# A change to a kernel

A Trainium2 kernel in raw Bass. Each change is traced through the code before it is run; then its result is given, and at the end why.

## The inputs

From the reference program:

~~~python
D_MODEL = 1024
BATCH = 1
SEQ = 512
DEPTH = 1
CHUNK = 64
CONV_W = D_MODEL
CONV_A_K = 3
LRU_W = D_MODEL
LRU_HEADS = 8
LRU_BW = LRU_W // LRU_HEADS
CONV_B_K = 4
LRU_C = 8.0
D_FF = 4 * D_MODEL
N_MOD = 6
N_IN = 3 * CONV_W + 2 * LRU_W + 2 * D_MODEL
EPS = 1e-6
SPLITS = (CONV_W, 2 * CONV_W, 3 * CONV_W, 3 * CONV_W + LRU_W,
          3 * CONV_W + 2 * LRU_W, 3 * CONV_W + 2 * LRU_W + D_MODEL)
kernel_name = "hybrid_shortconv_rglru_sandwich_adaln"
_drawn_inputs = setup_inputs
def setup_inputs(seed: int = 0) -> dict:
    key = jax.random.key(seed)
    ks = jax.random.split(key, 24)
    L, D = DEPTH, D_MODEL
    f32 = jnp.float32
    def nrm(k, shape, scale):
        return jax.random.normal(k, shape, f32) * scale
    u = jax.random.uniform(ks[15], (L, LRU_W), f32, 0.9, 0.999)
    return {
        "x": nrm(ks[0], (BATCH, SEQ, D), 1.0),
        "c": nrm(ks[1], (BATCH, D), 1.0),
        "w_mod": nrm(ks[2], (L, D, N_MOD * D), 0.5 * D ** -0.5),
        "b_mod": nrm(ks[3], (L, N_MOD * D), 0.02),
        "g_pre_mix": 1.0 + nrm(ks[4], (L, D), 0.02),
        "g_post_mix": 1.0 + nrm(ks[5], (L, D), 0.02),
        "w_in": nrm(ks[6], (L, D, N_IN), D ** -0.5),
        "conv_a_w": nrm(ks[7], (L, CONV_A_K, CONV_W), CONV_A_K ** -0.5),
        "conv_a_b": nrm(ks[8], (L, CONV_W), 0.02),
        "w_a_out": nrm(ks[9], (L, CONV_W, D), CONV_W ** -0.5),
        "conv_b_w": nrm(ks[10], (L, CONV_B_K, LRU_W), CONV_B_K ** -0.5),
        "conv_b_b": nrm(ks[11], (L, LRU_W), 0.02),
        "w_gate_r": nrm(ks[12], (L, LRU_HEADS, LRU_BW, LRU_BW), LRU_BW ** -0.5),
        "b_gate_r": nrm(ks[13], (L, LRU_W), 0.02),
        "w_gate_i": nrm(ks[14], (L, LRU_HEADS, LRU_BW, LRU_BW), LRU_BW ** -0.5),
        "b_gate_i": nrm(ks[16], (L, LRU_W), 0.02),
        "lru_lambda": jnp.log(u) - jnp.log1p(-u),
        "w_b_out": nrm(ks[17], (L, LRU_W, D), LRU_W ** -0.5),
        "w_o": nrm(ks[18], (L, D, D), D ** -0.5),
        "g_pre_mlp": 1.0 + nrm(ks[19], (L, D), 0.02),
        "g_post_mlp": 1.0 + nrm(ks[20], (L, D), 0.02),
        "w_mlp_up": nrm(ks[21], (L, D, D_FF), D ** -0.5),
        "w_mlp_down": nrm(ks[22], (L, D_FF, D), D_FF ** -0.5),
    }
def setup_inputs(seed=0):
    import zlib
    import numpy as np
    out = dict(_drawn_inputs(seed))
    spreads = {}
    factors = {'g_pre_mix': 5.911,
     'g_post_mix': 8.0,
     'conv_a_b': 64.0,
     'conv_b_b': 64.0,
     'b_gate_r': 200.0,
     'b_gate_i': 200.0,
     'g_pre_mlp': 28.139,
     'g_post_mlp': 104.964}
    for name, (base, spread) in spreads.items():
        noise = np.random.default_rng([zlib.crc32(name.encode()), seed]).standard_normal(out[name].shape)
        drawn = base * np.exp(spread * noise) if base else spread * noise
        out[name] = __import__('jax').numpy.asarray(drawn.astype(out[name].dtype))
    for name, factor in factors.items():
        out[name] = (out[name] * factor).astype(out[name].dtype)
    return out
~~~

## The kernel

This version passes the check below. Parts that the changes do not touch are left out, as marked.

~~~python
import concourse.bass as bass
from concourse import mybir
from contextlib import ExitStack
def hybrid_layer_kernel(nc, x, c, w_mod, b_mod, g_pre_mix, g_post_mix, w_in, conv_a_w, conv_a_b,
                        w_a_out, conv_b_w, conv_b_b, w_gate_r, b_gate_r, w_gate_i, b_gate_i,
                        lru_lambda, w_b_out, w_o, g_pre_mlp, g_post_mlp, w_mlp_up, w_mlp_down, out):
    f32 = mybir.dt.float32
    f32r = mybir.dt.float32r
    ALU = mybir.AluOpType
    ACT = mybir.ActivationFunctionType
    AX = mybir.AxisListType
    ds = bass.ds
    P = 128
    SEQ, D = x.shape[1], x.shape[2]
    NB = D // P
    TB = SEQ // P
    FB = w_mlp_up.shape[2] // P
    HALF = D // 2
    KA, KB = conv_a_w.shape[1], conv_b_w.shape[1]
    EPS = 1e-6
    LRU_C = 8.0
    RING = 4
    U_GATE, U_BOUT, U_WO, U_UP = 4 * NB, 8 * NB, 9 * NB, 10 * NB
    U_DOWN = U_UP + FB
    w_in_v = w_in[0].rearrange("(k p) n -> p k n", p=P)
    w_a_v = w_a_out[0].rearrange("(k p) n -> p k n", p=P)
    w_b_v = w_b_out[0].rearrange("(k p) n -> p k n", p=P)
    w_o_v = w_o[0].rearrange("(k p) n -> p k n", p=P)
    w_up_v = w_mlp_up[0].rearrange("(k p) n -> p k n", p=P)
    w_dn_v = w_mlp_down[0].rearrange("(k p) n -> p k n", p=P)
# ... lines 31 to 33 left out
    COL_B, COL_C, COL_V, COL_XB, COL_G, COL_UA, COL_UB = [j * D for j in range(7)]
    ctx = ExitStack()
    with ctx:
        def sem(name):
            return ctx.enter_context(nc.semaphore(name))
        def sb(name, shape, dt=f32):
            return ctx.enter_context(nc.sbuf_tensor(name, shape, dt))
# ... lines 41 to 54 left out
        KIB = 1024
        ROW = SEQ * 4
# ... lines 57 to 60 left out
        arena = ctx.enter_context(nc.sbuf_tensor("arena", [P, arena_bytes // 4], f32))
        O_XS, O_HT, O_YA, O_YB, O_RING, O_RAW, O_HM, O_MB, O_MR, O_GS = [
            base + KIB * k for k in (0, 16, 48, 80, 112, 144, 160, 176, 192, 200)]
        def at(name, shape, off, dt=f32):
            return nc.alloc_sbuf_tensor_at(name, shape, dt, offset=off)
# ... lines 66 to 75 left out
        hid = at("hid", [P, FB, SEQ], O_HT)
        yb_hi = at("yb_hi", [P, NB, SEQ], O_YB, f32r)
        yb_lo = at("yb_lo", [P, NB, SEQ], O_YB + 16 * KIB, f32r)
        h2_hi = at("h2_hi", [P, NB, SEQ], O_YB, f32r)
        h2_lo = at("h2_lo", [P, NB, SEQ], O_YB + 16 * KIB, f32r)
        w_hi = at("w_hi", [P, RING, D], O_RING, f32r)
        w_lo = at("w_lo", [P, RING, D], O_RING + 16 * KIB, f32r)
        raw = at("raw", [P, RING, D], O_RAW)
# ... lines 84 to 112 left out
        h2f = at("h2f", [P, NB, P], O_HM + 8 * KIB)
        junk = at("junk", [P, D], O_HM + 12 * KIB)
        junk0 = at("junk0", [P, D], O_GS)
        relu_t = at("relu_t", [P, 2, SEQ], O_GS)
        hd_hi = at("hd_hi", [P, RING, SEQ], O_HM, f32r)
        hd_lo = at("hd_lo", [P, RING, SEQ], O_HM + 8 * KIB, f32r)
        y2 = at("y2", [P, D], O_MR)
        junk2 = at("junk2", [P, D], O_GS)
        ps = ctx.enter_context(nc.psum_tensor("ps", [P, 8, HALF], f32))
        B_R, B_I, B_T0, B_T1 = 4, 5, 6, 7
        C_GX, C_GM, C_AW, C_AB, C_BW = 0, NB, 2 * NB, (2 + KA) * NB, (3 + KA) * NB
        C_BB = C_BW + KB * NB
        C_BR, C_BI, C_LAM = C_BB + NB, C_BB + 2 * NB, C_BB + 3 * NB
        C_BS, C_BC = C_LAM + NB, C_LAM + 2 * NB
        NCOL = C_BC + NB
# ... lines 128 to 156 left out
        loads_begun = sem("loads_begun")
# ... lines 158 to 181 left out
        w_hi_ready = sem("w_hi_ready")
        w_lo_ready = sem("w_lo_ready")
        unit_done = sem("unit_done")
# ... lines 185 to 223 left out
        gm_ready = sem("gm_ready")
# ... lines 225 to 241 left out
        h2_hi_ready = sem("h2_hi_ready")
        h2_lo_ready = sem("h2_lo_ready")
        relu_ready = sem("relu_ready")
        hid_ready = sem("hid_ready")
        hd_hi_ready = sem("hd_hi_ready")
        hd_lo_ready = sem("hd_lo_ready")
        z_done = sem("z_done")
# ... lines 249 to 253 left out
        raw_in = [raw_in0, raw_in1, raw_in2, raw_in3]
        xr_in = [xr_in0, xr_in1, xr_in2, xr_in3]
        mod0_in = [mod0_in0, mod0_in1, mod0_in2]
        modraw_in = [modraw_in0, modraw_in1]
        SP_STEPS = 16
        WO_ORDER = [0, 1, RING, 2, RING + 1, 3, RING + 2, RING + 3]
        def wo_count(k):
            return split_count(U_WO) + WO_ORDER.index(k)
        def split_count(u):
            return u - RING + 1
        def wait(eng, semaphore, count):
            if not isinstance(count, int) or count > 0:
                eng.wait_ge(semaphore, count)
        def mm3(dst, l_hi, l_lo, r_hi, r_lo, first, last):
            nc.tensor.matmul(dst, l_hi, r_hi, start=first, stop=False)
            nc.tensor.matmul(dst, l_hi, r_lo, start=False, stop=False)
            return nc.tensor.matmul(dst, l_lo, r_hi, start=False, stop=last)
        def load_vectors(eng, some, semaphore):
            for off, rows in some:
                eng.dma_start(vrows[off:off + rows.shape[0], :], rows).then_inc(semaphore, 16)
        block = ctx.enter_context(nc.Block())
        @block.sync
        def _(sp_eng):
            def load_unit(u, slot, src):
                wait(sp_eng, w_lo_ready, split_count(u - RING))
                sp_eng.sem_inc(loads_begun, 1)
                dst = raw[:, slot, :]
                if len(src.shape) == 3:
                    dst = dst.rearrange("p (k n) -> p k n", k=NB)
                sp_eng.dma_start(dst, src).then_inc(raw_in[slot], 16)
            def load_gates(n):
                wait(sp_eng, g_lo_ready, n)
                sp_eng.dma_start(graw[:, 0, :], w_gate_r[0, ds(n, 1)].rearrange("a p j -> p (a j)")).then_inc(graw_in, 16)
                sp_eng.dma_start(graw[:, 1, :], w_gate_i[0, ds(n, 1)].rearrange("a p j -> p (a j)")).then_inc(graw_in, 16)
            def load_mod0(i):
                wait(sp_eng, mod0_acc, NB // 2 * (i - M0_BUFS + 1))
                ks = slice(i % 2 * NB // 2, (i % 2 + 1) * NB // 2)
                for a in range(2):
                    col = a * D + i // 2 * 2 * P
                    sp_eng.dma_start(mod0_raw[:, i % M0_BUFS, :, a, :],
                                     w_mod_v[:, ks, col:col + 2 * P]).then_inc(mod0_in[i % M0_BUFS], 16)
            def load_first_units(ks, semaphore):
                for j, col in enumerate((COL_XB, COL_C, COL_V, COL_B)):
                    sp_eng.dma_start(raw0[:, j, :].rearrange("p (k n) -> p k n", k=NB)[:, ks, :],
                                     w_in_v[:, ks, col:col + P]).then_inc(semaphore, 16)
# ... lines 299 to 329 left out
            def mod_and_next(n, nxt, nxt_cols):
                for j, (view, col) in enumerate(nxt_cols):
                    wait(sp_eng, mod_acc, 8 * n + 2 * j - 2)
                    sp_eng.sem_inc(loads_begun, 1)
                    sp_eng.dma_start(modraw[:, j % 2, :, :],
                                     w_mod_v[:, 2 * j:2 * j + 2, ds(2 * D + n * HALF, HALF)]).then_inc(modraw_in[j % 2], 16)
                    load_unit(U_GATE + 4 * n + 4 + j, j, view[:, :, ds(col + nxt * P, P)])
# ... lines 337 to 343 left out
            sp_eng.dma_start(g_bc[:, 0, :], g_post_mix[0:1, :].to_broadcast([P, D])).then_inc(gbc_in, 16)
            sp_eng.dma_start(g_bc[:, 1, :], g_post_mlp[0:1, :].to_broadcast([P, D])).then_inc(gbc_in, 16)
            for k in range(NB):
                if k >= RING:
                    sp_eng.wait_ge(w_lo_ready, wo_count(k - RING))
                load_unit(U_WO + k, k % RING, w_o_v[:, k, :])
            sp_eng.wait_ge(m_f32, NB)
            for t in range(TB):
                sp_eng.dma_start(xs[:, t, :], x_v[:, t, :]).then_inc(xr_in[t], 16)
            with sp_eng.Fori(0, FB // RING) as q:
                for j in range(RING):
                    load_unit(U_UP + RING * q + j, j, w_up_v[:, :, ds((RING * q + j) * P, P)])
            with sp_eng.Fori(0, FB // RING) as q:
                for j in range(RING):
                    load_unit(U_DOWN + RING * q + j, j, w_dn_v[:, ds(RING * q + j, 1), :].rearrange("p a n -> p (a n)"))
            for t in range(TB):
                for h in range(2):
                    sp_eng.wait_ge(z_out, 2 * t + h + 1)
                    sp_eng.dma_start(out_v[:, t, h * HALF:(h + 1) * HALF],
                                     xs[:, t, h * HALF:(h + 1) * HALF]).then_inc(out_done, 16)
# ... lines 364 to 391 left out
        def _(act):
            A = nc.scalar.activation
            def split_hi(u, slot, u_free=None):
                if u_free is None:
                    u_free = 0 if isinstance(u, int) and u < 2 * RING else u - RING + 1
                wait(act, unit_done, u_free)
                act.wait_ge(raw_in[slot], 16 * (u // RING))
                A(w_hi[:, slot, :], raw[:, slot, :], ACT.Copy).then_inc(w_hi_ready, 1)
# ... lines 400 to 412 left out
            def first_units_hi(q):
                cs = slice(2 * q * P, 2 * (q + 1) * P)
                A(w0_hi[:, :, cs], raw0[:, :, cs], ACT.Copy).then_inc(w0_hi_ready, 1)
# ... lines 416 to 438 left out
            def split_gates(n):
                wait(act, gates_done, n)
                act.wait_ge(graw_in, 32 * (n + 1))
                A(g_hi[:, :, :], graw[:, :, :], ACT.Copy).then_inc(g_hi_ready, 1)
# ... lines 443 to 451 left out
            def recurrence_root(n):
                act.wait_ge(q2_ready, n + 1)
                A(q_t[:, :], q_t[:, :], ACT.Sqrt).then_inc(mult_ready, 1)
# ... lines 455 to 498 left out
            def mod_hi(n, hi):
                A(hi[:, :], modb[:, ds(n * HALF, HALF)], ACT.Copy).then_inc(mod_hi_ready, 1)
            def mod_columns(n):
                A(modb[:, ds(n * HALF, HALF)], ps[:, B_T0, :], ACT.Copy).then_inc(mod_copied, 1)
# ... lines 503 to 535 left out
            def w_o_hi(k):
                j = k % RING
                if k >= RING:
                    act.wait_ge(unit_done, U_BOUT + k + 1)
                act.wait_ge(raw_in[j], 16 * ((U_WO + k) // RING))
                A((wo2_hi if k < RING else w_hi)[:, j, :], raw[:, j, :], ACT.Copy).then_inc(w_hi_ready, 1)
# ... lines 542 to 566 left out
            def up_split_hi(j):
                split_hi(U_UP + j, j, U_WO + j + 1)
            for t in range(TB):
# ... lines 570 to 583 left out
                act.wait_ge(xn2_tr, t + 1)
                wait(act, h2_lo_ready, 2 * t)
                for k in range(NB // 2):
                    A(h2f[:, k, :], ps[:, B_R + 2 * (t % 2), k * P:(k + 1) * P], ACT.Identity,
                      scale=s_mlp[:, k:k + 1], bias=mcol[:, NB + k:NB + k + 1]).then_inc(h2_f32, 1)
                for part, semaphore in enumerate((h2_f32, h2_f32_dve)):
                    act.wait_ge(semaphore, NB // 2 * (t + 1))
                    ks = slice(part * NB // 2, (part + 1) * NB // 2)
                    A(h2_hi[:, ks, t * P:(t + 1) * P], h2f[:, ks, :], ACT.Copy).then_inc(h2_hi_ready, 1)
            def up(n, j):
                act.wait_ge(unit_done, U_UP + n + 1)
                wait(act, hid_ready, n - 1)
                A(relu_t[:, j % 2, :], ps[:, j, :], ACT.Relu).then_inc(relu_ready, 1)
                split_hi(U_UP + n + RING, j)
            def hidden_hi(n, j):
                if not isinstance(n, int):
                    act.wait_ge(unit_done, U_DOWN + n - RING + 1)
                act.wait_ge(hid_ready, n + 1)
                A(hd_hi[:, ds(j, 1), :], hid[:, ds(n, 1), :], ACT.Copy).then_inc(hd_hi_ready, 1)
            for n in range(2):
                up(n, n)
            with act.Fori(0, FB // RING - 1) as q:
                for j in range(RING):
                    up(RING * q + j + 2, (j + 2) % RING)
            for j in range(RING):
                hidden_hi(j, j)
            for n in range(FB - 2, FB):
                up(n, n % RING)
            with act.Fori(0, FB // RING - 1) as q:
                for j in range(RING):
                    hidden_hi(RING * q + j + RING, j)
# ... lines 615 to 628 left out
        def _(dve):
            V = nc.vector
            def f(t):
                return t.bitcast(f32)
            def split_lo(u, slot):
                dve.wait_ge(w_hi_ready, split_count(u))
                V.tensor_tensor(w_lo[:, slot, :], raw[:, slot, :], f(w_hi[:, slot, :]), ALU.subtract).then_inc(w_lo_ready, 1)
# ... lines 636 to 693 left out
            def evacuate(banks):
                for k in banks:
                    V.tensor_copy(xnt[:, k, :], ps[:, k, :]).then_inc(xnt_ready_dve, 1)
# ... lines 697 to 721 left out
            def diagonal_product(src, count):
                wait(dve, diag_step, 2 * count)
                V.tensor_tensor(picked, src.rearrange("p (b j) -> p b j", j=P),
                                ident[:, None, :].to_broadcast([P, HALF // P, P]), ALU.mult).then_inc(diag_step, 1)
            def diagonal_sum(dst, count):
                dve.wait_ge(diag_step, 2 * count + 1)
                V.tensor_reduce(dst, picked, AX.X, ALU.add).then_inc(diag_step, 1)
            def recurrence_gates(n):
                dve.wait_ge(i_ready, n + 1)
                V.tensor_tensor(i_t[:, :], i_t[:, :], xc[:, :], ALU.mult).then_inc(ix_ready, 1)
                dve.wait_ge(q_ready, n + 1)
                V.scalar_tensor_tensor(q_t[:, :], q_t[:, :], 1.0, t_t[:, :], ALU.add, ALU.mult).then_inc(q2_ready, 1)
            def recurrence_scan(n):
                dve.wait_ge(mult_ready, n + 1)
                dve.wait_ge(ix_ready, n + 1)
                V.tensor_tensor(i_t[:, :], i_t[:, :], q_t[:, :], ALU.mult).then_inc(bx_ready, 1)
                dve.wait_ge(bx_ready, n + 1)
                V.tensor_tensor_scan(hm[:, ds(n, 1), :].rearrange("p a n -> p (a n)"), a_t[:, :], i_t[:, :], 0.0, ALU.mult, ALU.add).then_inc(scan_ready, 1)
# ... lines 740 to 789 left out
            def mod_lo(n, hi):
                dve.wait_ge(mod_hi_ready, n + 1)
                V.tensor_tensor(modb_lo[:, ds(n * HALF, HALF)], modb[:, ds(n * HALF, HALF)], f(hi[:, :]),
                                ALU.subtract).then_inc(mod_lo_ready, 1)
# ... lines 794 to 822 left out
            def w_o_lo(k):
                j = k % RING
                dve.wait_ge(w_hi_ready, wo_count(k))
                hi, lo = (wo2_hi, wo2_lo) if k < RING else (w_hi, w_lo)
                V.tensor_tensor(lo[:, j, :], raw[:, j, :], f(hi[:, j, :]), ALU.subtract).then_inc(w_lo_ready, 1)
            for n in range(NB):
# ... lines 829 to 849 left out
                dve.wait_ge(m_hi_ready, n + 1)
                V.tensor_tensor(m_lo[:, n, :], hm[:, n, :], f(m_hi[:, n, :]), ALU.subtract).then_inc(m_lo_ready, 1)
                if n < RING:
                    split_lo(U_BOUT + n + RING, n)
            w_o_lo(NB - 1)
            dve.wait_ge(gm_ready, 1)
            dve.wait_ge(m_lo_ready, NB)
            for t in range(TB):
                for h in range(2):
# ... lines 859 to 873 left out
                dve.wait_ge(x1_rstd, t + 1)
                wait(dve, xn2_tr, t)
                V.tensor_scalar(xn2[:, :], xs[:, t, :], stat[:, 15:16], None, ALU.mult).then_inc(xn2_ready, 1)
                if t == TB - 2:
                    split_lo(U_UP + 1, 1)
                    split_lo(U_UP + 2, 2)
                dve.wait_ge(xn2_tr, t + 1)
                wait(dve, h2_lo_ready, 2 * t)
                for k in range(NB // 2, NB):
                    V.tensor_scalar(h2f[:, k, :], ps[:, B_I + 2 * (t % 2), (k - NB // 2) * P:(k - NB // 2 + 1) * P],
                                    s_mlp[:, k:k + 1], mcol[:, NB + k:NB + k + 1], ALU.mult, ALU.add).then_inc(h2_f32_dve, 1)
                for part in range(2):
                    dve.wait_ge(h2_hi_ready, 2 * t + part + 1)
                    ks = slice(part * NB // 2, (part + 1) * NB // 2)
                    V.tensor_tensor(h2_lo[:, ks, t * P:(t + 1) * P], h2f[:, ks, :], f(h2_hi[:, ks, t * P:(t + 1) * P]),
                                    ALU.subtract).then_inc(h2_lo_ready, 1)
            V.tensor_tensor(modb[:, 3 * D:4 * D], modb[:, 3 * D:4 * D], g_bc[:, 1, :], ALU.mult).then_inc(gm_ready, 1)
            def up(n, j):
                dve.wait_ge(relu_ready, n + 1)
                r = relu_t[:, j % 2:j % 2 + 1, :]
                V.tensor_tensor(hid[:, ds(n, 1), :], r, r, ALU.mult).then_inc(hid_ready, 1)
                split_lo(U_UP + n + RING, j)
            def hidden_lo(n, j):
                dve.wait_ge(hd_hi_ready, n + 1)
                V.tensor_tensor(hd_lo[:, ds(j, 1), :], hid[:, ds(n, 1), :], f(hd_hi[:, ds(j, 1), :]),
                                ALU.subtract).then_inc(hd_lo_ready, 1)
            for n in range(2):
                up(n, n)
            with dve.Fori(0, FB // RING - 1) as q:
                for j in range(RING):
                    up(RING * q + j + 2, (j + 2) % RING)
            for j in range(RING):
                hidden_lo(j, j)
            for n in range(FB - 2, FB):
                up(n, n % RING)
            with dve.Fori(0, FB // RING - 1) as q:
                for j in range(RING):
                    hidden_lo(RING * q + j + RING, j)
                    split_lo(U_DOWN + RING * q + j + RING, j)
            dve.wait_ge(gm_ready, 2)
            for t in range(TB):
                for h in range(2):
# ... lines 916 to 929 left out
        def _(pe):
            def column_unit(u, slot, r_hi, r_lo, bank):
                pe.wait_ge(w_lo_ready, split_count(u))
                for k in range(NB):
                    last = mm3(ps[:, bank, :], w_hi[:, slot, k * P:(k + 1) * P], w_lo[:, slot, k * P:(k + 1) * P],
                               r_hi[:, k, :], r_lo[:, k, :], k == 0, k == NB - 1)
                last.then_inc(unit_done, 1)
# ... lines 937 to 951 left out
            def mod0_columns(p):
                pe.wait_ge(mod0_acc, NB * (p + 1))
                for j in (2 * p, 2 * p + 1):
                    for a in range(2):
                        last = nc.tensor.matmul(ps[:, B_T1, a * NB + j:a * NB + j + 1], mod0[:, a, j * P:(j + 1) * P],
                                                ones[:, 0:1], start=True, stop=True)
                last.then_inc(mod0_sum, 1)
# ... lines 959 to 978 left out
            def gates(n):
                pe.wait_ge(xc_lo_ready, n + 1)
                pe.wait_ge(g_lo_ready, n + 1)
                wait(pe, r_ready, n)
                mm3(ps[:, B_R, :], g_hi[:, 0, :], g_lo[:, 0, :], xc_hi[:, :], xc_lo[:, :], True, True)
                wait(pe, i_ready, n)
                mm3(ps[:, B_I, :], g_hi[:, 1, :], g_lo[:, 1, :], xc_hi[:, :], xc_lo[:, :], True, True).then_inc(gates_done, 1)
# ... lines 986 to 1013 left out
            def mod_columns(n, hi):
                pe.wait_ge(mod_lo_ready, n + 1)
                wait(pe, mod_copied, n)
                nc.tensor.matmul(ps[:, B_T0, :], ones[:, :].bitcast(f32r), hi[:, :], start=True, stop=False)
                nc.tensor.matmul(ps[:, B_T0, :], ones[:, :].bitcast(f32r), modb_lo[:, ds(n * HALF, HALF)], start=False, stop=True).then_inc(mod_sum, 1)
# ... lines 1019 to 1031 left out
            TR_AFTER = 5
            def transposes(t):
                pe.wait_ge(xn2_ready, t + 1)
                if t >= 2:
                    pe.wait_ge(h2_f32, NB // 2 * (t - 1))
                    pe.wait_ge(h2_f32_dve, NB // 2 * (t - 1))
                for k in range(NB):
                    last = nc.tensor.transpose(ps[:, B_R + k // 4 + 2 * (t % 2), (k % 4) * P:(k % 4 + 1) * P],
                                               xn2[:, k * P:(k + 1) * P], ident[:, :])
                last.then_inc(xn2_tr, 1)
            for t in range(TB):
# ... lines 1043 to 1047 left out
                for k in order:
# ... lines 1049 to 1056 left out
                    if t == TB - 1:
                        last.then_inc(unit_done, 1)
                    if t >= 1 and k == order[TR_AFTER]:
                        transposes(t - 1)
                if t < TB - 1:
                    last.then_inc(y_done, 1)
            def up_first(j, tokens, halfway=lambda: None):
                pe.wait_ge(w_lo_ready, split_count(U_UP + j))
                for k in range(NB):
                    if k % (NB // 2) == 0:
                        pe.wait_ge(h2_lo_ready, 2 * (tokens.stop // P) - 1 + k // (NB // 2))
                    last = mm3(ps[:, j, tokens], w_hi[:, j, k * P:(k + 1) * P], w_lo[:, j, k * P:(k + 1) * P],
                               h2_hi[:, k, tokens], h2_lo[:, k, tokens], k == 0, k == NB - 1)
                    if k == NB // 2 - 1:
                        halfway()
                if tokens.start > 0:
                    last.then_inc(unit_done, 1)
            first, second = slice(0, SEQ // 2), slice(SEQ // 2, SEQ)
            up_first(0, first)
            up_first(1, first)
            pe.wait_ge(y_gained, 2 * TB)
            up_first(2, first, lambda: transposes(TB - 1))
            up_first(3, first)
            for j in range(RING):
                up_first(j, second)
            with pe.Fori(1, FB // RING) as q:
                for j in range(RING):
                    pe.wait_ge(relu_ready, RING * (q - 1) + j + 1)
                    column_unit(U_UP + RING * q + j, j, h2_hi, h2_lo, j)
            def down(slot, t, first, last, halves=range(2)):
                for h in halves:
                    cs = slice(h * HALF, (h + 1) * HALF)
                    mm = mm3(ps[:, 2 * t + h, :], hd_hi[:, slot, t * P:(t + 1) * P], hd_lo[:, slot, t * P:(t + 1) * P],
                             w_hi[:, slot, cs], w_lo[:, slot, cs], first, last)
                return mm
            def split_ready(n):
                pe.wait_ge(hd_lo_ready, n + 1)
                pe.wait_ge(w_lo_ready, split_count(U_DOWN + n))
            split_ready(0)
            for t in (2, 3, 0, 1):
                if t == 0:
                    pe.wait_ge(relu_ready, FB)
                mm = down(0, t, True, False)
            mm.then_inc(unit_done, 1)
            for n in range(1, RING):
                split_ready(n)
                for t in range(TB):
                    mm = down(n, t, False, False)
                mm.then_inc(unit_done, 1)
            with pe.Fori(1, FB // RING - 1) as q:
                for j in range(RING):
# ... lines 1108 to 1123 left out
_INS = ['x', 'c', 'w_mod', 'b_mod', 'g_pre_mix', 'g_post_mix', 'w_in', 'conv_a_w', 'conv_a_b',
        'w_a_out', 'conv_b_w', 'conv_b_b', 'w_gate_r', 'b_gate_r', 'w_gate_i', 'b_gate_i',
        'lru_lambda', 'w_b_out', 'w_o', 'g_pre_mlp', 'g_post_mlp', 'w_mlp_up', 'w_mlp_down']
_OUTS = [((1, 512, 1024), 'float32')]
def kernel(**inputs):
# ... lines 1129 to 1134 left out
    for name in _INS:
        a = _np.ascontiguousarray(inputs[name])
        arrays[f"in_{name}_dram"] = a
        args.append(nc.dram_tensor(f"in_{name}_dram", a.shape, _mybir.dt.from_np(a.dtype), kind="ExternalInput").ap())
    for i, (shape, dtype) in enumerate(_OUTS):
        dt = _mybir.dt.from_np(_np.dtype(dtype))
        args.append(nc.dram_tensor(f"out_{i}_dram", shape, dt, kind="ExternalOutput").ap())
# ... lines 1142 to 1145 left out
~~~

## The check

Each version is built for the chip and then run in the instruction-level simulator with its race detector on. The run must end, and the outputs must be finite and agree with the reference within bounds. A version can fail by a data race, a semaphore race, a deadlock, NaN or inf, wrong values, a read of memory that it has not written, or a refusal by the build. The simulator fills memory that was never written with NaN and refuses most reads of bytes that still belong to an earlier tile.

## Change 1, to the kernel above

~~~diff
--- before.py
+++ after.py
@@ -21,7 +21,11 @@
     LRU_C = 8.0
     RING = 4
     U_GATE, U_BOUT, U_WO, U_UP = 4 * NB, 8 * NB, 9 * NB, 10 * NB
-    U_DOWN = U_UP + FB
+    NCONV = RING
+    NPAIR = (FB - NCONV) // 2
+    U_DOWN = U_UP + NCONV
+    QUAD, TOK = NB // 2 * P, SEQ // 2
+    PRODUCTS, SPLITS = 7, 4
     w_in_v = w_in[0].rearrange("(k p) n -> p k n", p=P)
     w_a_v = w_a_out[0].rearrange("(k p) n -> p k n", p=P)
     w_b_v = w_b_out[0].rearrange("(k p) n -> p k n", p=P)
@@ -76,8 +80,8 @@
         hid = at("hid", [P, FB, SEQ], O_HT)
         yb_hi = at("yb_hi", [P, NB, SEQ], O_YB, f32r)
         yb_lo = at("yb_lo", [P, NB, SEQ], O_YB + 16 * KIB, f32r)
-        h2_hi = at("h2_hi", [P, NB, SEQ], O_YB, f32r)
-        h2_lo = at("h2_lo", [P, NB, SEQ], O_YB + 16 * KIB, f32r)
+        h2_hi = at("h2_hi", [P, 2, NB, TOK], O_YB, f32r)
+        h2_lo = at("h2_lo", [P, 2, NB, TOK], O_YB + 16 * KIB, f32r)
         w_hi = at("w_hi", [P, RING, D], O_RING, f32r)
         w_lo = at("w_lo", [P, RING, D], O_RING + 16 * KIB, f32r)
         raw = at("raw", [P, RING, D], O_RAW)
@@ -114,6 +118,21 @@
         junk = at("junk", [P, D], O_HM + 12 * KIB)
         junk0 = at("junk0", [P, D], O_GS)
         relu_t = at("relu_t", [P, 2, SEQ], O_GS)
+        h2v = at("h2v", [P, 2, 2, NB // 2 * TOK], O_YA + 16 * KIB)
+        tx_hi = [at(f"tx_hi{i}", [P, NB // 2, TOK], off, f32r)
+                 for i, off in enumerate((O_HM, O_HM + 4 * KIB, O_MB, O_MB + 8 * KIB))]
+        tx_lo = [at(f"tx_lo{i}", [P, NB // 2, TOK], off, f32r)
+                 for i, off in enumerate((O_HM + 8 * KIB, O_HM + 12 * KIB, O_MB + 4 * KIB, O_MR))]
+        wop_hi = at("wop_hi", [P, PRODUCTS, QUAD], O_RING, f32r)
+        wop_lo = at("wop_lo", [P, PRODUCTS, QUAD], O_RING + 16 * KIB, f32r)
+        up_raw = at("up_raw", [P, 2, 4, QUAD], O_RAW)
+        sums21 = at("sums21", [P, 2, QUAD], O_YB + 8 * KIB)
+        sums34 = at("sums34", [P, 2, QUAD], O_YB + 24 * KIB)
+        sums13 = at("sums13", [P, 2, 14 * KIB // 4], O_YB + 10 * KIB)
+        p1_sb = at("p1_sb", [P, TOK], O_MR + 4 * KIB)
+        u2_sb = at("u2_sb", [P, TOK], O_MR + 5 * KIB)
+        p5_sb = at("p5_sb", [P, TOK], O_MR + 6 * KIB)
+        cf = at("cf", [P, 2, SEQ], O_GS)
         hd_hi = at("hd_hi", [P, RING, SEQ], O_HM, f32r)
         hd_lo = at("hd_lo", [P, RING, SEQ], O_HM + 8 * KIB, f32r)
         y2 = at("y2", [P, D], O_MR)
@@ -242,6 +261,25 @@
         h2_hi_ready = sem("h2_hi_ready")
         h2_lo_ready = sem("h2_lo_ready")
         relu_ready = sem("relu_ready")
+        h2v_ready = sem("h2v_ready")
+        tx_f32 = sem("tx_f32")
+        tx_hi_ready = sem("tx_hi_ready")
+        tx_lo_ready = sem("tx_lo_ready")
+        b12_free = sem("b12_free")
+        up_raw_in0 = sem("up_raw_in0")
+        up_raw_in1 = sem("up_raw_in1")
+        sums_ready = sem("sums_ready")
+        wop_hi_ready = sem("wop_hi_ready")
+        wop_lo_ready = sem("wop_lo_ready")
+        prod_done = sem("prod_done")
+        p1_copied = sem("p1_copied")
+        u2_copied = sem("u2_copied")
+        p5_copied = sem("p5_copied")
+        c11_ready = sem("c11_ready")
+        c22_ready = sem("c22_ready")
+        c12_ready = sem("c12_ready")
+        cf1_relu = sem("cf1_relu")
+        cf2_relu = sem("cf2_relu")
         hid_ready = sem("hid_ready")
         hd_hi_ready = sem("hd_hi_ready")
         hd_lo_ready = sem("hd_lo_ready")
@@ -255,6 +293,7 @@
         xr_in = [xr_in0, xr_in1, xr_in2, xr_in3]
         mod0_in = [mod0_in0, mod0_in1, mod0_in2]
         modraw_in = [modraw_in0, modraw_in1]
+        up_raw_in = [up_raw_in0, up_raw_in1]
         SP_STEPS = 16
         WO_ORDER = [0, 1, RING, 2, RING + 1, 3, RING + 2, RING + 3]
         def wo_count(k):
@@ -264,10 +303,25 @@
         def wait(eng, semaphore, count):
             if not isinstance(count, int) or count > 0:
                 eng.wait_ge(semaphore, count)
-        def mm3(dst, l_hi, l_lo, r_hi, r_lo, first, last):
-            nc.tensor.matmul(dst, l_hi, r_hi, start=first, stop=False)
-            nc.tensor.matmul(dst, l_hi, r_lo, start=False, stop=False)
-            return nc.tensor.matmul(dst, l_lo, r_hi, start=False, stop=last)
+        def mm3(dst, l_hi, l_lo, r_hi, r_lo, first, last, chained=False):
+            nc.tensor.matmul(dst, l_hi, r_hi, start=first, stop=False, skip_group_check=chained)
+            nc.tensor.matmul(dst, l_hi, r_lo, start=False, stop=False, skip_group_check=chained)
+            return nc.tensor.matmul(dst, l_lo, r_hi, start=False, stop=last, skip_group_check=chained)
+        OP_A11, OP_A12, OP_S2, OP_S1, OP_S3, OP_S4, OP_A22 = range(PRODUCTS)
+        AFTER_P1, AFTER_P2, AFTER_P6, AFTER_P5, AFTER_P7, AFTER_P3, AFTER_P4 = range(1, PRODUCTS + 1)
+        R1 = (4, 7)
+        R2 = (5, 0)
+        R3 = (6, 1)
+        TX2, TX1, TX3, TX4 = range(4)
+        h2v_of = {TX1: h2v[:, 0, 0, :], TX3: h2v[:, 1, 0, :], TX2: h2v[:, 1, 1, :], TX4: h2v[:, 0, 1, :]}
+        def over_pairs(eng, step):
+            step(0, 0, True)
+            step(1, 1, True)
+            with eng.Fori(1, NPAIR // 2 - 1) as q:
+                step(2 * q, 0, True)
+                step(2 * q + 1, 1, True)
+            step(NPAIR - 2, 0, True)
+            step(NPAIR - 1, 1, False)
         def load_vectors(eng, some, semaphore):
             for off, rows in some:
                 eng.dma_start(vrows[off:off + rows.shape[0], :], rows).then_inc(semaphore, 16)
@@ -350,10 +404,29 @@
             sp_eng.wait_ge(m_f32, NB)
             for t in range(TB):
                 sp_eng.dma_start(xs[:, t, :], x_v[:, t, :]).then_inc(xr_in[t], 16)
-            with sp_eng.Fori(0, FB // RING) as q:
-                for j in range(RING):
-                    load_unit(U_UP + RING * q + j, j, w_up_v[:, :, ds((RING * q + j) * P, P)])
-            with sp_eng.Fori(0, FB // RING) as q:
+            for j in range(NCONV):
+                load_unit(U_UP + j, j, w_up_v[:, :, j * P:(j + 1) * P])
+            def load_pair(n, b):
+                if isinstance(n, int) and n < 2:
+                    sp_eng.wait_ge(w_lo_ready, split_count(U_UP + 2 * b + 1))
+                else:
+                    sp_eng.wait_ge(wop_lo_ready, SPLITS * (n - 1))
+                sp_eng.sem_inc(loads_begun, 1)
+                lower, upper = slice(0, NB // 2), slice(NB // 2, NB)
+                f1, f2 = NCONV * P + 2 * n * P, NCONV * P + 2 * n * P + P
+                for i, (ks, col) in enumerate(((lower, f2), (upper, f2), (lower, f1), (upper, f1))):
+                    sp_eng.dma_start(up_raw[:, b, i, :].rearrange("p (k n) -> p k n", k=NB // 2),
+                                     w_up_v[:, ks, ds(col, P)]).then_inc(up_raw_in[b], 16)
+            load_pair(0, 0)
+            load_pair(1, 1)
+            with sp_eng.Fori(1, NPAIR // 2) as q:
+                load_pair(2 * q, 0)
+                load_pair(2 * q + 1, 1)
+            for j in range(RING):
+                sp_eng.wait_ge(wop_lo_ready, SPLITS * (NPAIR - 1 + j // 2))
+                sp_eng.sem_inc(loads_begun, 1)
+                sp_eng.dma_start(raw[:, j, :], w_dn_v[:, j, :]).then_inc(raw_in[j], 16)
+            with sp_eng.Fori(1, FB // RING) as q:
                 for j in range(RING):
                     load_unit(U_DOWN + RING * q + j, j, w_dn_v[:, ds(RING * q + j, 1), :].rearrange("p a n -> p (a n)"))
             for t in range(TB):
@@ -589,26 +662,100 @@
                 for part, semaphore in enumerate((h2_f32, h2_f32_dve)):
                     act.wait_ge(semaphore, NB // 2 * (t + 1))
                     ks = slice(part * NB // 2, (part + 1) * NB // 2)
-                    A(h2_hi[:, ks, t * P:(t + 1) * P], h2f[:, ks, :], ACT.Copy).then_inc(h2_hi_ready, 1)
-            def up(n, j):
-                act.wait_ge(unit_done, U_UP + n + 1)
-                wait(act, hid_ready, n - 1)
+                    A(h2_hi[:, t // 2, ks, t % 2 * P:(t % 2 + 1) * P], h2f[:, ks, :], ACT.Copy).then_inc(h2_hi_ready, 1)
+            def conv_hidden(j):
+                act.wait_ge(unit_done, U_UP + j + 1)
+                wait(act, hid_ready, j - 1)
                 A(relu_t[:, j % 2, :], ps[:, j, :], ACT.Relu).then_inc(relu_ready, 1)
-                split_hi(U_UP + n + RING, j)
+                act.wait_ge(relu_ready, j + 1)
+                A(hid[:, j, :], relu_t[:, j % 2, :], ACT.Square).then_inc(hid_ready, 1)
+            def tx_split_hi(i, count):
+                act.wait_ge(tx_f32, count)
+                A(tx_hi[i][:, :, :].rearrange("p k n -> p (k n)"), h2v_of[i], ACT.Copy).then_inc(tx_hi_ready, 1)
+            def op_hi_a1(n, b):
+                act.wait_ge(up_raw_in[b], 64 * (n // 2 + 1) if isinstance(n, int) else 32 * (n - b + 2))
+                A(wop_hi[:, OP_A11:OP_A12 + 1, :], up_raw[:, b, 2:4, :], ACT.Copy).then_inc(wop_hi_ready, 1)
+            def op_hi_s21(n):
+                act.wait_ge(sums_ready, 3 * n + 2)
+                A(wop_hi[:, OP_S2:OP_S1 + 1, :], sums21[:, :, :], ACT.Copy).then_inc(wop_hi_ready, 1)
+            def op_hi_s34(n):
+                act.wait_ge(sums_ready, 3 * n + 3)
+                A(wop_hi[:, OP_S3:OP_S4 + 1, :], sums34[:, :, :], ACT.Copy).then_inc(wop_hi_ready, 1)
+            def op_hi_a22(n, b):
+                A(wop_hi[:, OP_A22, :], up_raw[:, b, 1, :], ACT.Copy).then_inc(wop_hi_ready, 1)
+            def hidden_f1(n):
+                act.wait_ge(c12_ready, n + 1)
+                A(cf[:, 0, :], cf[:, 0, :], ACT.Relu).then_inc(cf1_relu, 1)
+                act.wait_ge(cf1_relu, n + 1)
+                A(hid[:, ds(NCONV + 2 * n, 1), :], cf[:, 0:1, :], ACT.Square).then_inc(hid_ready, 1)
+            def hidden_f2(n, b):
+                act.wait_ge(prod_done, PRODUCTS * n + AFTER_P4)
+                A(cf[:, 1, 0:TOK], ps[:, R1[b], 0:TOK], ACT.Relu, scale=-1.0).then_inc(cf2_relu, 1)
+                act.wait_ge(c22_ready, n + 1)
+                A(cf[:, 1, TOK:SEQ], cf[:, 1, TOK:SEQ], ACT.Relu, scale=-1.0).then_inc(cf2_relu, 1)
+                act.wait_ge(cf2_relu, 2 * n + 2)
+                A(hid[:, ds(NCONV + 2 * n + 1, 1), :], cf[:, 1:2, :], ACT.Square).then_inc(hid_ready, 1)
+            def pair(n, b, more):
+                first = isinstance(n, int) and n == 0
+                wait(act, prod_done, PRODUCTS * n)
+                if first:
+                    act.wait_ge(unit_done, U_UP + NCONV)
+                op_hi_a22(n, b)
+                if not first:
+                    hidden_f1(n - 1)
+                act.wait_ge(prod_done, PRODUCTS * n + AFTER_P1)
+                wait(act, c11_ready, n)
+                if first:
+                    act.wait_ge(gm_ready, 2)
+                A(p1_sb[:, :], ps[:, R1[b], 0:TOK], ACT.Copy).then_inc(p1_copied, 1)
+                if more:
+                    act.wait_ge(prod_done, PRODUCTS * n + AFTER_P2)
+                    op_hi_a1(n + 1, 1 - b)
+                act.wait_ge(prod_done, PRODUCTS * n + AFTER_P6)
+                wait(act, c12_ready, n)
+                A(u2_sb[:, :], ps[:, R1[b], 0:TOK], ACT.Copy).then_inc(u2_copied, 1)
+                act.wait_ge(prod_done, PRODUCTS * n + AFTER_P5)
+                wait(act, c22_ready, n)
+                A(p5_sb[:, :], ps[:, R2[b], 0:TOK], ACT.Copy).then_inc(p5_copied, 1)
+                if more:
+                    op_hi_s21(n + 1)
+                if not first:
+                    hidden_f2(n - 1, 1 - b)
+                if more:
+                    act.wait_ge(prod_done, PRODUCTS * n + AFTER_P3)
+                    op_hi_s34(n + 1)
             def hidden_hi(n, j):
                 if not isinstance(n, int):
                     act.wait_ge(unit_done, U_DOWN + n - RING + 1)
                 act.wait_ge(hid_ready, n + 1)
                 A(hd_hi[:, ds(j, 1), :], hid[:, ds(n, 1), :], ACT.Copy).then_inc(hd_hi_ready, 1)
-            for n in range(2):
-                up(n, n)
-            with act.Fori(0, FB // RING - 1) as q:
-                for j in range(RING):
-                    up(RING * q + j + 2, (j + 2) % RING)
-            for j in range(RING):
-                hidden_hi(j, j)
-            for n in range(FB - 2, FB):
-                up(n, n % RING)
+            def down_hi(j, products):
+                act.wait_ge(prod_done, PRODUCTS * (NPAIR - 1) + products)
+                act.wait_ge(raw_in[j], 16 * ((U_DOWN + j) // RING))
+                A(w_hi[:, j, :], raw[:, j, :], ACT.Copy).then_inc(w_hi_ready, 1)
+            tx_split_hi(TX1, 1)
+            conv_hidden(0)
+            tx_split_hi(TX2, 3)
+            op_hi_a1(0, 0)
+            conv_hidden(1)
+            tx_split_hi(TX3, 2)
+            tx_split_hi(TX4, 4)
+            conv_hidden(2)
+            op_hi_s21(0)
+            conv_hidden(3)
+            op_hi_s34(0)
+            over_pairs(act, pair)
+            act.wait_ge(prod_done, PRODUCTS * (NPAIR - 1) + AFTER_P5)
+            down_hi(0, AFTER_P2)
+            hidden_hi(0, 0)
+            hidden_hi(1, 1)
+            down_hi(1, AFTER_P5)
+            hidden_f1(NPAIR - 1)
+            down_hi(2, AFTER_P3)
+            hidden_hi(2, 2)
+            down_hi(3, AFTER_P4)
+            hidden_f2(NPAIR - 1, 1)
+            hidden_hi(3, 3)
             with act.Fori(0, FB // RING - 1) as q:
                 for j in range(RING):
                     hidden_hi(RING * q + j + RING, j)
@@ -852,6 +999,10 @@
                 if n < RING:
                     split_lo(U_BOUT + n + RING, n)
             w_o_lo(NB - 1)
+            def h2_value(half):
+                V.tensor_tensor(h2v[:, half, :, :].rearrange("p a n -> p (a n)"),
+                                f(h2_hi[:, half, :, :]).rearrange("p k n -> p (k n)"),
+                                f(h2_lo[:, half, :, :]).rearrange("p k n -> p (k n)"), ALU.add).then_inc(h2v_ready, 1)
             dve.wait_ge(gm_ready, 1)
             dve.wait_ge(m_lo_ready, NB)
             for t in range(TB):
@@ -874,6 +1025,9 @@
                 dve.wait_ge(x1_rstd, t + 1)
                 wait(dve, xn2_tr, t)
                 V.tensor_scalar(xn2[:, :], xs[:, t, :], stat[:, 15:16], None, ALU.mult).then_inc(xn2_ready, 1)
+                if t == TB - 1:
+                    dve.wait_ge(h2_lo_ready, 4)
+                    h2_value(0)
                 if t == TB - 2:
                     split_lo(U_UP + 1, 1)
                     split_lo(U_UP + 2, 2)
@@ -885,27 +1039,95 @@
                 for part in range(2):
                     dve.wait_ge(h2_hi_ready, 2 * t + part + 1)
                     ks = slice(part * NB // 2, (part + 1) * NB // 2)
-                    V.tensor_tensor(h2_lo[:, ks, t * P:(t + 1) * P], h2f[:, ks, :], f(h2_hi[:, ks, t * P:(t + 1) * P]),
-                                    ALU.subtract).then_inc(h2_lo_ready, 1)
+                    at_t = (slice(None), t // 2, ks, slice(t % 2 * P, (t % 2 + 1) * P))
+                    V.tensor_tensor(h2_lo[at_t], h2f[:, ks, :], f(h2_hi[at_t]), ALU.subtract).then_inc(h2_lo_ready, 1)
             V.tensor_tensor(modb[:, 3 * D:4 * D], modb[:, 3 * D:4 * D], g_bc[:, 1, :], ALU.mult).then_inc(gm_ready, 1)
-            def up(n, j):
-                dve.wait_ge(relu_ready, n + 1)
-                r = relu_t[:, j % 2:j % 2 + 1, :]
-                V.tensor_tensor(hid[:, ds(n, 1), :], r, r, ALU.mult).then_inc(hid_ready, 1)
-                split_lo(U_UP + n + RING, j)
+            b11, b21, b12, b22 = h2v[:, 0, 0, :], h2v[:, 0, 1, :], h2v[:, 1, 0, :], h2v[:, 1, 1, :]
+            def tx_split_lo(i, count):
+                dve.wait_ge(tx_hi_ready, count)
+                V.tensor_tensor(tx_lo[i][:, :, :].rearrange("p k n -> p (k n)"), h2v_of[i],
+                                f(tx_hi[i][:, :, :]).rearrange("p k n -> p (k n)"), ALU.subtract).then_inc(tx_lo_ready, 1)
+            def sum_13(n, b):
+                dve.wait_ge(up_raw_in[b], 64 * (n // 2 + 1) if isinstance(n, int) else 32 * (n - b + 2))
+                V.tensor_tensor(sums13[:, :, 0:QUAD], up_raw[:, b, 1:3, :],
+                                up_raw[:, b, 0:1, :].to_broadcast([P, 2, QUAD]), ALU.add).then_inc(sums_ready, 1)
+            def sum_2(n, b):
+                dve.wait_ge(sums_ready, 3 * n + 1)
+                V.tensor_tensor(sums21[:, 0, :], sums21[:, 1, :], up_raw[:, b, 2, :], ALU.add).then_inc(sums_ready, 1)
+            def sum_4(n, b):
+                dve.wait_ge(sums_ready, 3 * n + 2)
+                V.tensor_tensor(sums34[:, 1, :], sums21[:, 0, :], up_raw[:, b, 3, :], ALU.add).then_inc(sums_ready, 1)
+            def op_lo_a1(n, b):
+                dve.wait_ge(wop_hi_ready, SPLITS * n + 1)
+                V.tensor_tensor(wop_lo[:, OP_A11:OP_A12 + 1, :], up_raw[:, b, 2:4, :], f(wop_hi[:, OP_A11:OP_A12 + 1, :]),
+                                ALU.subtract).then_inc(wop_lo_ready, 1)
+            def op_lo_s21(n):
+                dve.wait_ge(wop_hi_ready, SPLITS * n + 2)
+                V.tensor_tensor(wop_lo[:, OP_S2:OP_S1 + 1, :], sums21[:, :, :], f(wop_hi[:, OP_S2:OP_S1 + 1, :]),
+                                ALU.subtract).then_inc(wop_lo_ready, 1)
+            def op_lo_s34(n):
+                dve.wait_ge(wop_hi_ready, SPLITS * n + 3)
+                V.tensor_tensor(wop_lo[:, OP_S3:OP_S4 + 1, :], sums34[:, :, :], f(wop_hi[:, OP_S3:OP_S4 + 1, :]),
+                                ALU.subtract).then_inc(wop_lo_ready, 1)
+            def op_lo_a22(n, b):
+                dve.wait_ge(wop_hi_ready, SPLITS * n + 4)
+                V.tensor_tensor(wop_lo[:, OP_A22, :], up_raw[:, b, 1, :], f(wop_hi[:, OP_A22, :]),
+                                ALU.subtract).then_inc(wop_lo_ready, 1)
+            def pair(n, b, more):
+                op_lo_s34(n)
+                op_lo_a22(n, b)
+                if more:
+                    sum_13(n + 1, 1 - b)
+                    sum_2(n + 1, 1 - b)
+                dve.wait_ge(prod_done, PRODUCTS * n + AFTER_P2)
+                dve.wait_ge(p1_copied, n + 1)
+                wait(dve, cf1_relu, n)
+                wait(dve, hid_ready, NCONV + 2 * n - 1)
+                V.tensor_tensor(cf[:, 0, 0:TOK], p1_sb[:, :], ps[:, R3[b], 0:TOK], ALU.add).then_inc(c11_ready, 1)
+                if more:
+                    sum_4(n + 1, 1 - b)
+                    op_lo_a1(n + 1, 1 - b)
+                dve.wait_ge(prod_done, PRODUCTS * n + AFTER_P7)
+                dve.wait_ge(p5_copied, n + 1)
+                wait(dve, hid_ready, NCONV + 2 * n)
+                V.tensor_tensor(cf[:, 1, TOK:SEQ], p5_sb[:, :], ps[:, R1[b], 0:TOK], ALU.add).then_inc(c22_ready, 1)
+                if more:
+                    op_lo_s21(n + 1)
+                dve.wait_ge(prod_done, PRODUCTS * n + AFTER_P3)
+                dve.wait_ge(u2_copied, n + 1)
+                V.tensor_tensor(cf[:, 0, TOK:SEQ], u2_sb[:, :], ps[:, R2[b], 0:TOK], ALU.add).then_inc(c12_ready, 1)
             def hidden_lo(n, j):
                 dve.wait_ge(hd_hi_ready, n + 1)
                 V.tensor_tensor(hd_lo[:, ds(j, 1), :], hid[:, ds(n, 1), :], f(hd_hi[:, ds(j, 1), :]),
                                 ALU.subtract).then_inc(hd_lo_ready, 1)
-            for n in range(2):
-                up(n, n)
-            with dve.Fori(0, FB // RING - 1) as q:
-                for j in range(RING):
-                    up(RING * q + j + 2, (j + 2) % RING)
-            for j in range(RING):
-                hidden_lo(j, j)
-            for n in range(FB - 2, FB):
-                up(n, n % RING)
+            dve.wait_ge(h2_lo_ready, 2 * TB)
+            h2_value(1)
+            dve.wait_ge(h2v_ready, 2)
+            V.tensor_tensor(b11, b11, b12, ALU.subtract).then_inc(tx_f32, 1)
+            dve.wait_ge(tx_f32, 1)
+            V.tensor_tensor(b12, b22, b12, ALU.subtract).then_inc(tx_f32, 1)
+            V.scalar_tensor_tensor(b22, b11, -1.0, b22, ALU.mult, ALU.subtract).then_inc(tx_f32, 1)
+            dve.wait_ge(tx_f32, 3)
+            V.scalar_tensor_tensor(b21, b22, -1.0, b21, ALU.mult, ALU.subtract).then_inc(tx_f32, 1)
+            tx_split_lo(TX1, 1)
+            tx_split_lo(TX2, 2)
+            op_lo_a1(0, 0)
+            tx_split_lo(TX3, 3)
+            dve.wait_ge(b12_free, 1)
+            sum_13(0, 0)
+            sum_2(0, 0)
+            sum_4(0, 0)
+            tx_split_lo(TX4, 4)
+            op_lo_s21(0)
+            over_pairs(dve, pair)
+            split_lo(U_DOWN, 0)
+            hidden_lo(0, 0)
+            hidden_lo(1, 1)
+            split_lo(U_DOWN + 1, 1)
+            split_lo(U_DOWN + 2, 2)
+            hidden_lo(2, 2)
+            split_lo(U_DOWN + 3, 3)
+            hidden_lo(3, 3)
             with dve.Fori(0, FB // RING - 1) as q:
                 for j in range(RING):
                     hidden_lo(RING * q + j + RING, j)
@@ -1060,29 +1282,61 @@
                         transposes(t - 1)
                 if t < TB - 1:
                     last.then_inc(y_done, 1)
-            def up_first(j, tokens, halfway=lambda: None):
+            def up_first(j, half, halfway=lambda: None):
                 pe.wait_ge(w_lo_ready, split_count(U_UP + j))
                 for k in range(NB):
                     if k % (NB // 2) == 0:
-                        pe.wait_ge(h2_lo_ready, 2 * (tokens.stop // P) - 1 + k // (NB // 2))
-                    last = mm3(ps[:, j, tokens], w_hi[:, j, k * P:(k + 1) * P], w_lo[:, j, k * P:(k + 1) * P],
-                               h2_hi[:, k, tokens], h2_lo[:, k, tokens], k == 0, k == NB - 1)
+                        pe.wait_ge(h2_lo_ready, 4 * half + 3 + k // (NB // 2))
+                    last = mm3(ps[:, j, half * TOK:(half + 1) * TOK], w_hi[:, j, k * P:(k + 1) * P],
+                               w_lo[:, j, k * P:(k + 1) * P], h2_hi[:, half, k, :], h2_lo[:, half, k, :],
+                               k == 0, k == NB - 1)
                     if k == NB // 2 - 1:
                         halfway()
-                if tokens.start > 0:
+                        if half == 1 and j == NCONV - 1:
+                            last.then_inc(b12_free, 1)
+                if half == 1:
                     last.then_inc(unit_done, 1)
-            first, second = slice(0, SEQ // 2), slice(SEQ // 2, SEQ)
-            up_first(0, first)
-            up_first(1, first)
+            up_first(0, 0)
+            up_first(1, 0)
             pe.wait_ge(y_gained, 2 * TB)
-            up_first(2, first, lambda: transposes(TB - 1))
-            up_first(3, first)
-            for j in range(RING):
-                up_first(j, second)
-            with pe.Fori(1, FB // RING) as q:
-                for j in range(RING):
-                    pe.wait_ge(relu_ready, RING * (q - 1) + j + 1)
-                    column_unit(U_UP + RING * q + j, j, h2_hi, h2_lo, j)
+            up_first(2, 0, lambda: transposes(TB - 1))
+            up_first(3, 0)
+            for j in range(NCONV):
+                up_first(j, 1)
+            def product(op, x_hi, x_lo, bank, opens, closes):
+                for k in range(NB // 2):
+                    cs = slice(k * P, (k + 1) * P)
+                    last = mm3(ps[:, bank, 0:TOK], wop_hi[:, op, cs], wop_lo[:, op, cs], x_hi[:, k, :], x_lo[:, k, :],
+                               opens and k == 0, closes and k == NB // 2 - 1, True)
+                last.then_inc(prod_done, 1)
+            h11 = h2_hi[:, 0, 0:NB // 2, :], h2_lo[:, 0, 0:NB // 2, :]
+            h21 = h2_hi[:, 0, NB // 2:NB, :], h2_lo[:, 0, NB // 2:NB, :]
+            h22 = h2_hi[:, 1, NB // 2:NB, :], h2_lo[:, 1, NB // 2:NB, :]
+            def pair(n, b, more):
+                first = isinstance(n, int) and n == 0
+                pe.wait_ge(wop_lo_ready, SPLITS * n + 1)
+                wait(pe, cf2_relu, 2 * n - 3)
+                product(OP_A11, *h11, R1[b], True, True)
+                if isinstance(n, int) and n == 1:
+                    pe.wait_ge(relu_ready, 2)
+                wait(pe, c11_ready, n - 1)
+                product(OP_A12, *h21, R3[b], True, True)
+                pe.wait_ge(wop_lo_ready, SPLITS * n + 2)
+                pe.wait_ge(p1_copied, n + 1)
+                if first:
+                    pe.wait_ge(tx_lo_ready, 4)
+                product(OP_S2, tx_hi[TX2], tx_lo[TX2], R1[b], False, True)
+                wait(pe, c12_ready, n - 1)
+                product(OP_S1, tx_hi[TX1], tx_lo[TX1], R2[b], True, True)
+                pe.wait_ge(wop_lo_ready, SPLITS * n + 3)
+                pe.wait_ge(u2_copied, n + 1)
+                product(OP_S3, tx_hi[TX3], tx_lo[TX3], R1[b], False, True)
+                pe.wait_ge(p5_copied, n + 1)
+                product(OP_S4, *h22, R2[b], False, True)
+                pe.wait_ge(wop_lo_ready, SPLITS * n + 4)
+                pe.wait_ge(c22_ready, n + 1)
+                product(OP_A22, tx_hi[TX4], tx_lo[TX4], R1[b], False, True)
+            over_pairs(pe, pair)
             def down(slot, t, first, last, halves=range(2)):
                 for h in halves:
                     cs = slice(h * HALF, (h + 1) * HALF)
@@ -1093,9 +1347,13 @@
                 pe.wait_ge(hd_lo_ready, n + 1)
                 pe.wait_ge(w_lo_ready, split_count(U_DOWN + n))
             split_ready(0)
-            for t in (2, 3, 0, 1):
+            pe.wait_ge(relu_ready, NCONV)
+            pe.wait_ge(c12_ready, NPAIR - 1)
+            for t in (1, 2, 3, 0):
+                if t == 3:
+                    pe.wait_ge(cf2_relu, 2 * NPAIR - 1)
                 if t == 0:
-                    pe.wait_ge(relu_ready, FB)
+                    pe.wait_ge(c12_ready, NPAIR)
                 mm = down(0, t, True, False)
             mm.then_inc(unit_done, 1)
             for n in range(1, RING):
~~~

### Trace

**1. Hunks in order.**
- Constants: `NCONV`=4, `NPAIR`=14, `U_DOWN`=84, `QUAD`=512, `TOK`=256.
- `h2_hi`/`h2_lo` become `[P,2,NB,TOK]`, same bytes.
- New overlays: `h2v`, `tx_*`, `wop_*`, `up_raw`, `sums*`, `p1_sb`, `u2_sb`, `p5_sb`, `cf`. Nineteen new semaphores.
- `mm3` gains `chained`. Bank pairs `R1`=(4,7), `R2`=(5,0), `R3`=(6,1), plus `over_pairs`.
- SP: four plain up units, `load_pair`, four down loads.
- ACT, DVE, PE: four plain units, then pairs of seven products, then a reordered entry to the down projection.

**2. Algebra.** `up_raw` slots 0 to 3 hold A21, A22, A11, A12. `sum_13` gives S1=A21+A22 and A11+A21; `sum_2` gives S1+A11; `sum_4` adds A12. This is the seven-product scheme with row 1 of A negated and everything negated again. It needs TX1=B11-B12, TX2=-TX1-B22, TX3=B22-B12 and TX4=-TX2-B21. The four DVE lines give exactly these. Bank R1 ends as -C21, and `p5_sb` plus R1 is -C22; `scale=-1.0` restores both. `p1_sb` plus R3 is C11; `u2_sb` plus R2 is C12. The columns `NCONV * P + 2 * n * P` match `hid` row `NCONV + 2 * n`. Values are right.

**3. Overlays of the sums.** `sums21` covers O_YB+8..12K. `sums13` has stride 14 KiB: row 0 at 10K is `sums21[1]`, row 1 at 24K is `sums34[0]`. The access stops at `0:QUAD`, so the declared tail past 112K is never touched. The overwritten bytes are B12 hi and lo. Is B12 still read? PE's last use is unit 3, half 1, k=3, which carries `b12_free`, and DVE waits on it; its own read in `h2_value(1)` is behind `h2v_ready` 2. B22 at 12..16K and 28..32K survives for `h22`.

**4. The transformed operands.** `tx_lo[TX2]` takes the bytes of `h2f`, behind `dve.wait_ge(h2_lo_ready, 2 * TB)`. `p1_sb` to `p5_sb` wait for `gm_ready` 2. `h2v` at 64..80K is later `hid` rows 24 to 31, first written for n=10, long after the splits. The base lines of `modb`, `g_bc` and `wo2_*` are left out. `h2_value(0)` follows `x1_rstd` for t=3, with lines before it also left out, so no tenancy fault shows.

**5. Is there a same-engine hazard in the four DVE transforms?** The second reads b22 and the third overwrites it, with only `tx_f32` 1 waited. This is a write after a read, not a read after a write. The Trainium skill states that VectorE is strict FIFO and that an unheld following instruction can start earlier than the drain suggests; the measured stale case is read after write. Here the write streams elements in the same order, behind reads already issued, so a stale value is unlikely. Every dependent read has its wait: TX1 behind 1, TX2 behind 3. The same shape recurs where `sum_13(n+1)` writes what `op_lo_s34(n)` read, with `op_lo_a22` between. How the detector treats this order is the open point.

**6. Weight operand ring.** `wop_hi` ops 0-1, 2-3, 4-5 and 6 lie on `w_hi` slots 0, 1, 2 and 3. First writes: a1 after `conv_hidden(0)` (unit 0 done), s21 after unit 2, s34 after unit 3, a22 after `unit_done` 84. Counts in pair n: a22 is 4n+4, a1(n+1) 4n+5, s21 4n+6, s34 4n+7. DVE increments in the same order. Rewrites wait for P2, P5, P3 and the whole pair, matching the product order A11, A12, S2, S1, S3, S4, A22.

**7. Raw loads.** Each `load_pair` adds 64. For n=0 the integer form gives 64. For n=2q the form `32 * (n - b + 2)` gives 64(q+1), and for n=2q+1 with b=1 the same. Reload n waits for `wop_lo_ready` 4(n-1), which is a22 of n-2, the last reader of that buffer. Pairs 0 and 1 wait for the splits of units 81 and 83. Down slots 0 and 1 wait for 52, slots 2 and 3 for 56. `raw_in` then reaches 16*21, which `down_hi` asks for. No stray increment can satisfy an earlier wait.

**8. Banks, first and middle trips.** Pair 0 uses 4, 5, 6: the transposes there were read before `h2_lo_ready` 8, through DVE order into `wop_lo_ready`. Pair 1 uses 7, 1, 0; `relu_ready` 2 frees 0 and 1. Pair 2 returns to bank 4 behind `cf2_relu` 1, the C21 read of pair 0; `c11_ready` and `c12_ready` n-1 free R3 and R2. Inside a pair P6 waits `p1_copied`, P7 `u2_copied`, P3 `p5_copied`, P4 `c22_ready`. By the Trainium skill, a matmul without `first_mm` adds where the bit is set; P1 and P5 set those columns, and reads do not clear them.

**9. `cf` and the copies.** `cf` lies on `relu_t`. At n=0 DVE waits `hid_ready` 3 for row 0 and 4 for row 1. In the middle, 4+2n-1 is `hidden_f1(n-1)` and 4+2n is `hidden_f2(n-1)`. ACT's write of `cf[:, 1, 0:TOK]` waits P4, itself behind `c22_ready`. `p1_sb`, `u2_sb` and `p5_sb` are rewritten only after `c11_ready`, `c12_ready` and `c22_ready` reach n.

**10. Circular waits?** ACT pair n starts at `prod_done` 7n; P4(n-1) needs c22(n-1), which needs f2(n-2), done in ACT pair n-1. c22(n) needs f2(n-1), which ACT issues after P5(n) and s21, neither needing c22(n). `op_hi_s34(n+1)` waits P3(n) and `sum_4`, both free. `over_pairs` runs n=0, 1, 2..11, 12, 13 on all three engines. No cycle forms.

**11. Entry to down.** t=1 takes banks 2, 3 behind `relu_ready` 4. t=2 takes 4, 5: is f2(12) finished with bank 4? A22(13) waited c22_ready 14, whose writer waited `hid_ready` 30, which is f2(12). t=3 waits `cf2_relu` 27; t=0 waits `c12_ready` 14. `down_hi` frees slots by P2, P5, P3, P4. `hd_hi` covers TX2 and TX1, waited by AFTER_P5. ACT and DVE handle 0 to 3 in one order, none needing down's `unit_done`. `split_count(84)` is 81, one after the four up splits.

**12. Legality.** Each DVE add has at most one PSUM input; all operands start at partition 0; products write 256 fp32 columns of one bank. Each f32r operand is written as f32r before its read.

**13. Weighing.** No printed line yields a certain fault. The riskiest new access is bank 4 at t=2 of down, closed by `wait(dve, hid_ready, NCONV + 2 * n)` through `c22_ready`. Remaining doubt lies in omitted tenancies, the unwaited DVE overwrites and extra rounding. The version is expected to pass.

Verdict before the run: it passes the check (chance of passing: 79 in 100).

### Result

The version read memory that it had not written, or went out of bounds.

~~~text
RuntimeError: Attempt to read data for sbuf tensor sums21_118 (id: 90) accessed memory that's potentially conflicting with
  - sums13_120 (line 69, 
~~~

## Why change 1 failed

Another version passed the same check. Against the failing version:

~~~diff
--- before.py
+++ after.py
@@ -126,9 +126,8 @@
         wop_hi = at("wop_hi", [P, PRODUCTS, QUAD], O_RING, f32r)
         wop_lo = at("wop_lo", [P, PRODUCTS, QUAD], O_RING + 16 * KIB, f32r)
         up_raw = at("up_raw", [P, 2, 4, QUAD], O_RAW)
-        sums21 = at("sums21", [P, 2, QUAD], O_YB + 8 * KIB)
-        sums34 = at("sums34", [P, 2, QUAD], O_YB + 24 * KIB)
-        sums13 = at("sums13", [P, 2, 14 * KIB // 4], O_YB + 10 * KIB)
+        sums = at("sums", [P, 16, QUAD], O_YB + 8 * KIB)
+        sums21, sums34, sums13 = sums[:, 0:2, :], sums[:, 8:10, :], sums[:, 1:15:7, :]
         p1_sb = at("p1_sb", [P, TOK], O_MR + 4 * KIB)
         u2_sb = at("u2_sb", [P, TOK], O_MR + 5 * KIB)
         p5_sb = at("p5_sb", [P, TOK], O_MR + 6 * KIB)
@@ -1049,7 +1048,7 @@
                                 f(tx_hi[i][:, :, :]).rearrange("p k n -> p (k n)"), ALU.subtract).then_inc(tx_lo_ready, 1)
             def sum_13(n, b):
                 dve.wait_ge(up_raw_in[b], 64 * (n // 2 + 1) if isinstance(n, int) else 32 * (n - b + 2))
-                V.tensor_tensor(sums13[:, :, 0:QUAD], up_raw[:, b, 1:3, :],
+                V.tensor_tensor(sums13, up_raw[:, b, 1:3, :],
                                 up_raw[:, b, 0:1, :].to_broadcast([P, 2, QUAD]), ALU.add).then_inc(sums_ready, 1)
             def sum_2(n, b):
                 dve.wait_ge(sums_ready, 3 * n + 1)
@@ -1077,6 +1076,7 @@
                 op_lo_s34(n)
                 op_lo_a22(n, b)
                 if more:
+                    dve.wait_ge(wop_lo_ready, SPLITS * n + 3)
                     sum_13(n + 1, 1 - b)
                     sum_2(n + 1, 1 - b)
                 dve.wait_ge(prod_done, PRODUCTS * n + AFTER_P2)
~~~

The checker ties bytes to the tensor name that wrote them. The message points to this: a read "for sbuf tensor sums21_118" touched memory "potentially conflicting with" `sums13_120`.

`sums21` starts at `O_YB + 8 * KIB` with rows of 2 KiB, so `sums21[:, 1, :]` is 10..12K. `sums13` starts at `O_YB + 10 * KIB` with a 14 KiB row stride, so its written rows are 10..12K and 24..26K. The second is `sums34[:, 0, :]`. `sum_13(0, 0)` writes both rows as `sums13`. Then `sum_2` waits for `sums_ready` 1 and reads `sums21[:, 1, :]`, S1's bytes under a name that never wrote them. In code order that is the first read of `sums21`, since `op_hi_s21` waits for `sums_ready` 2, so it is the read that the message refuses. `op_hi_s34` would meet the same at `sums34[:, 0, :]` (not run).

Hunk 1 allocates one tensor `sums` and takes `sums[:, 0:2, :]`, `sums[:, 8:10, :]` and `sums[:, 1:15:7, :]` as views. Rows 1 and 8 are still 10K and 24K. Hunk 2 only drops the slice that the padded shape needed. Bytes and values stay the same, but each row is now written and read under the one name `sums`, which satisfies the checker. Hunk 3 adds a wait for `op_lo_s34(n)` before `sum_13(n + 1, 1 - b)`. It sits inside `pair`, after the `sum_2(0, 0)` that was refused, so it did not remove this fault; whether it was needed is not shown.

By the code's own addresses, and with the wait on `sums_ready` between write and read, this aliasing would not harm a chip (no chip run was made). Only the checker objects.

The trace in hindsight. Step 3 went wrong. It found the deciding overlap, "row 0 at 10K is `sums21[1]`, row 1 at 24K is `sums34[0]`", and saw no fault in it. It then asked only whether B12 was still read. It assumed that a matching address was enough and never asked under which name S1 is written before `V.tensor_tensor(sums21[:, 0, :], sums21[:, 1, :], ...)` reads it.

The three separate `at(...)` lines, the destination `sums13[:, :, 0:QUAD]` and the stated check, which refuses bytes that still belong to an earlier tile, would have shown the refusal. No printed instruction writes `sums21[:, 1, :]` or `sums34[:, 0, :]` under those names.

Step 13's "No printed line yields a certain fault" is therefore false as well, and its expected pass with it; it placed the risk at bank 4 and the remaining doubt elsewhere. Step 4's "no tenancy fault shows" concerns the transformed operands, whose layout the passing version keeps, and is not refuted. Step 5's open point, the unwaited overwrite by `sum_13(n+1)`, is not settled by the failing run, which stopped earlier; the passing version adds a wait there and leaves the overwrite of `b22` unwaited. Step 3's remark on the tail past 112K was harmless: the passing `sums` declares 8K..40K, further into the ring, and still passes. The recounted addresses, load thresholds and slot counts hold.

To carry over. When overlapping SBUF tensors are allocated at fixed offsets so that one strided write fills rows of two others, check that each read uses the tensor that wrote those bytes; equal addresses do not satisfy this checker, while views of one allocation do.
